# A change to a kernel

A Trainium2 kernel in raw Bass. Each change is traced through the code before it is run; then its result is given, and at the end why.

## The inputs

From the reference program:

~~~python
D_MODEL = 1024
BATCH = 1
SEQ = 1024
DEPTH = 1
DEC_BATCH = 8
DEC_SEQ = 4
PAST_LEN = 1024
PAGE_SIZE = 128
A_HEADS = 8
A_HEAD_DIM = 64
A_ROT_DIM = A_HEAD_DIM // 4
A_PATTERNS = ((128, 1), (512, 4), (2048, 16))
A_MAX_WINDOW = 2048
A_WIDTH = A_HEADS * A_HEAD_DIM
B_HEADS = 8
B_NOPE_DIM = 64
B_ROPE_DIM = 32
B_V_DIM = 64
B_Q_LORA = 384
B_KV_LORA = 256
D_FF = 4 * D_MODEL
PLE_DIM = 256
ROPE_THETA = 500000.0
RMS_EPS = 1e-6
Q_BLOCK = 128
IN_SPLITS = (A_WIDTH, A_WIDTH, A_WIDTH, B_Q_LORA, B_KV_LORA, B_ROPE_DIM, D_MODEL, D_MODEL)
D_IN = sum(IN_SPLITS)
kernel_name = 'hybrid_dilated_mla_decoder_step'
_drawn_inputs = setup_inputs
def setup_inputs(seed: int = 0) -> dict:
    key = jax.random.key(seed)
    ks = jax.random.split(key, 26)
    n_pages = PAST_LEN // PAGE_SIZE
    n_used = DEC_BATCH * n_pages
    n_phys = (5 * n_used + 3) // 4
    wb = min(A_MAX_WINDOW, PAST_LEN)
    f32 = jnp.float32
    def nrm(k, shape, scale=1.0):
        return jax.random.normal(k, shape, f32) * scale
    def gain(k, shape):
        return 1.0 + 0.05 * jax.random.normal(k, shape, f32)
    page_table = jax.random.permutation(ks[6], n_phys)[:n_used].reshape(DEC_BATCH, n_pages).astype(jnp.int32)
    return {
        'x_prompt': nrm(ks[0], (BATCH, SEQ, D_MODEL)),
        'x_sample': nrm(ks[1], (DEC_BATCH, DEC_SEQ, D_MODEL)),
        'cache_win_k': nrm(ks[2], (DEPTH, DEC_BATCH, wb, A_HEADS, A_HEAD_DIM)),
        'cache_win_v': nrm(ks[3], (DEPTH, DEC_BATCH, wb, A_HEADS, A_HEAD_DIM)),
        'cache_ckv': nrm(ks[4], (DEPTH, n_phys, PAGE_SIZE, B_KV_LORA)),
        'cache_kpe': nrm(ks[5], (DEPTH, n_phys, PAGE_SIZE, B_ROPE_DIM)),
        'page_table': page_table,
        'p_prompt': nrm(ks[7], (DEPTH, BATCH, SEQ, PLE_DIM)),
        'p_sample': nrm(ks[8], (DEPTH, DEC_BATCH, DEC_SEQ, PLE_DIM)),
        'g_mix': gain(ks[9], (DEPTH, D_MODEL)),
        'w_in': nrm(ks[10], (DEPTH, D_MODEL, D_IN), D_MODEL ** -0.5),
        'g_q': gain(ks[11], (DEPTH, B_Q_LORA)),
        'w_uq': nrm(ks[12], (DEPTH, B_Q_LORA, B_HEADS * (B_NOPE_DIM + B_ROPE_DIM)), B_Q_LORA ** -0.5),
        'g_kv': gain(ks[13], (DEPTH, B_KV_LORA)),
        'w_uk': nrm(ks[14], (DEPTH, B_KV_LORA, B_HEADS, B_NOPE_DIM), B_KV_LORA ** -0.5),
        'w_uv': nrm(ks[15], (DEPTH, B_KV_LORA, B_HEADS, B_V_DIM), B_KV_LORA ** -0.5),
        'w_oa': nrm(ks[16], (DEPTH, A_WIDTH, D_MODEL), A_WIDTH ** -0.5),
        'w_ob': nrm(ks[17], (DEPTH, B_HEADS * B_V_DIM, D_MODEL), (B_HEADS * B_V_DIM) ** -0.5),
        'w_o': nrm(ks[18], (DEPTH, D_MODEL, D_MODEL), D_MODEL ** -0.5),
        'g_ffn': gain(ks[19], (DEPTH, D_MODEL)),
        'w_up': nrm(ks[20], (DEPTH, D_MODEL, D_FF), D_MODEL ** -0.5),
        'w_down': nrm(ks[21], (DEPTH, D_FF, D_MODEL), D_FF ** -0.5),
        'g_ple': gain(ks[22], (DEPTH, D_MODEL)),
        'w_ple_gate': nrm(ks[23], (DEPTH, D_MODEL, D_MODEL), D_MODEL ** -0.5),
        'w_ple': nrm(ks[24], (DEPTH, PLE_DIM, D_MODEL), PLE_DIM ** -0.5),
        'g_final': gain(ks[25], (D_MODEL,)),
    }
def setup_inputs(seed=0):
    import zlib
    import numpy as np
    out = dict(_drawn_inputs(seed))
    spreads = {}
    factors = {'cache_kpe': 3.624, 'g_q': 8.0, 'g_ple': 22.136}
    for name, (base, spread) in spreads.items():
        noise = np.random.default_rng([zlib.crc32(name.encode()), seed]).standard_normal(out[name].shape)
        drawn = base * np.exp(spread * noise) if base else spread * noise
        out[name] = __import__('jax').numpy.asarray(drawn.astype(out[name].dtype))
    for name, factor in factors.items():
        out[name] = (out[name] * factor).astype(out[name].dtype)
    return out
~~~

## The kernel

This version passes the check below. Parts that the changes do not touch are left out, as marked.

~~~python
import itertools
from contextlib import ExitStack
import numpy as np
import concourse.bass as bass
from concourse import mybir
F32 = mybir.dt.float32
F32R = mybir.dt.float32r
I32 = mybir.dt.int32
ALU = mybir.AluOpType
ACT = mybir.ActivationFunctionType
P = 128
D = 1024
SEQ = 1024
NSEQ, TDEC = 8, 4
NS = NSEQ * TDEC
T = SEQ + NS
NT = SEQ // P + 1
ROWS = [P] * (NT - 1) + [NS]
NCH = 3
CH = T // NCH
# ... lines 21 to 25 left out
BH = E + RD
# ... lines 27 to 44 left out
R2 = R1 + 2 * KD * T * BYTES
RW = R2 + 2 * KD * T * BYTES
RX = RW + 6 * KD * P * BYTES
RM = RX + KD * T * BYTES
# ... lines 49 to 59 left out
class Program:
    def __init__(self, nc, io):
# ... lines 62 to 97 left out
        self.y_prompt = io["y_prompt"]
        self.y_sample = io["y_sample"]
# ... lines 100 to 107 left out
def build(nc, io):
    with ExitStack() as ctx:
# ... lines 110 to 115 left out
        g.bank = ctx.enter_context(nc.psum_tensor("bank", [P, 8, 512], F32))
        dram = lambda name, shape: nc.dram_tensor(name, shape, F32, kind="Internal").ap()
        g.xt_d = dram("xt_d", (P, KD, T))
        g.p_t_d = dram("p_t_d", (P, 2, T))
        g.gate_d = dram("gate_d", (2, KD, P, T))
        g.q_d = dram("q_d", (T, H * E))
        g.k_d = dram("k_d", (T, H * E))
        g.v_d = dram("v_d", (T, H * E))
# ... lines 124 to 128 left out
        g.rstd_bc = room("rstd_bc", [P, T])
# ... lines 130 to 132 left out
        g.sq = room("tail_square", [P, CH])
        g.root = room("lat_root", [P, 2, NT])
        g.w_loaded = [ctx.enter_context(nc.semaphore(f"w_loaded{j}")) for j in range(2)]
        g.w_hi, g.w_split, g.full, g.free = (
            ctx.enter_context(nc.semaphore(n)) for n in ("w_hi", "w_split", "full", "free"))
# ... lines 138 to 140 left out
        g.h_hi = room("h_hi", [P, KD, T], F32R)
        g.h_lo = room("h_lo", [P, KD, T], F32R)
# ... lines 143 to 147 left out
        g.qb_t = room("qb_t", [P, H, T])
# ... lines 149 to 153 left out
        g.ckv_t = room("ckv_t", [P, 2, T])
# ... lines 155 to 168 left out
        g.o_hi = room("o_hi", [P, KD, T], F32R)
        g.o_lo = room("o_lo", [P, KD, T], F32R)
# ... lines 171 to 192 left out
def project_natural(g):
# ... lines 194 to 227 left out
    (consts, x_squared, tr, t_copied, hg_ready, hi_done, lo_done, stat_ready, rstd_ready, diag_ready, bc_full,
     bc_got, gain_in, gain_t, set_up, got_gain, p_full, p_got, rstd8_set) = map(g.sem, (
         "consts", "x_squared", "tr", "t_copied", "hg_ready", "hi_done", "lo_done", "stat_ready", "rstd_ready",
         "diag_ready", "bc_full", "bc_got", "gain_in", "gain_t", "set_up", "got_gain", "p_full", "p_got", "rstd8_set"))
# ... lines 232 to 253 left out
    with nc.Block() as block:
        @block.sync
        def _(sp):
            def load_x(t):
# ... lines 258 to 261 left out
                sp.dma_start(x_nat[:ROWS[t], t % 3, :], src).then_inc(x_in[t % 3], 16)
            def load_p(t):
# ... lines 264 to 266 left out
                sp.dma_start(p_nat[:ROWS[t], t % 2, :], src).then_inc(p_in[t % 2], 16)
# ... lines 268 to 277 left out
            for n, gain in enumerate((g.g_mix, g.g_ffn, g.g_ple, g.g_final)):
# ... lines 279 to 286 left out
            for t in range(NT):
                sp.wait_ge(t_copied, 2 * t + 2)
                toks = slice(t * P, t * P + ROWS[t])
                sp.dma_start(g.xt_d[:, :, toks], x_t[:, t % 2, :, :ROWS[t]]).then_inc(x_out[t % 2], 16)
# ... lines 291 to 301 left out
            for t in range(NT):
                sp.wait_ge(p_got, t + 1)
                toks = slice(t * P, t * P + ROWS[t])
                sp.dma_start(g.p_t_d[:, :, toks], p_t[:, t % 2, :, :ROWS[t]]).then_inc(p_out[t % 2], 16)
# ... lines 306 to 314 left out
            for t in range(NT):
                r = ROWS[t]
                sp.wait_ge(normed, t + 1)
                sp.wait_ge(turned, t + 1)
                for out, new, part in ((g.ckv_prompt, g.ckv_sample, slice(0, KL)), (g.kpe_prompt, g.kpe_sample, slice(KL, KL + RD))):
                    dst = out[0, 0, t * P:(t + 1) * P, :] if t < NT - 1 else new[0].rearrange("n t c -> (n t) c")
                    sp.dma_start(dst, g.ckv[:r, t, part]).then_inc(lat_out, 16)
# ... lines 322 to 326 left out
        def _(pool):
            for n in range(2 * NT):
                t, half = divmod(n, 2)
                pool.wait_ge(hi_done, n + 1)
                where = (slice(None), slice(4 * half, 4 * half + 4), slice(t * P, t * P + ROWS[t]))
                pool.tensor_tensor(g.h_lo[where], hg[:, n % 2, :, :ROWS[t]], g.h_hi[where].bitcast(F32),
# ... lines 333 to 350 left out
        def _(pe):
            def turn_x(t):
                pe.wait_ge(x_in[t % 3], 16 * (t // 3 + 1))
                for half in range(2):
# ... lines 355 to 357 left out
                    for k in range(4):
                        at = (4 * half + k) * P
                        last = pe.transpose(g.bank[:, 4 + n % 2, k * P:k * P + ROWS[t]],
                                            x_nat[:ROWS[t], t % 3, at:at + P], g.ident[:ROWS[t], :ROWS[t]])
                    last.then_inc(tr, 1)
            def product(s):
# ... lines 364 to 371 left out
                toks = slice(t * P, t * P + ROWS[t])
                out = g.bank[:ROWS[t], s % 4, :n]
# ... lines 374 to 391 left out
            for t in range(NT):
                r = ROWS[t]
# ... lines 394 to 397 left out
                if t >= 6:
                    pe.wait_ge(bc_got, 1)
# ... lines 400 to 413 left out
        def _(act):
# ... lines 415 to 424 left out
            def take(s):
                b, t = steps[s]
                r, n = ROWS[t], BLK_COLS[b][1]
# ... lines 428 to 458 left out
            for t in range(NT):
# ... lines 460 to 462 left out
                act.activation(square[:ROWS[t], :], x_nat[:ROWS[t], t % 3, :], ACT.Square,
                               accum_out=stat[:ROWS[t], t:t + 1]).then_inc(x_squared, 1)
                for half in range(2):
                    n = 2 * t + half
                    act.wait_ge(hg_ready, n + 1)
                    act.activation(g.h_hi[:, 4 * half:4 * half + 4, t * P:t * P + ROWS[t]], hg[:, n % 2, :, :ROWS[t]],
# ... lines 469 to 474 left out
            for s in range(NT - 4, 5 * NT):
# ... lines 476 to 483 left out
                if 2 * NT <= s < 3 * NT:
                    t = s - 2 * NT
                    for which, (x, w) in enumerate(((g.cq, QL), (g.ckv, KL))):
                        if t or which:
                            act.wait_ge(squared, 2 * t + which)
                        act.activation(lat_square[:ROWS[t], :w], x[:ROWS[t], t, :w], ACT.Square,
                                       accum_out=lat_stat[:ROWS[t], which, t:t + 1]).then_inc(squared, 1)
        @block.vector
        def _(dve):
# ... lines 493 to 498 left out
            for t in range(NT):
                for half in range(2):
                    n = 2 * t + half
                    r = ROWS[t]
# ... lines 503 to 518 left out
            for t in range(NT):
                r = ROWS[t]
# ... lines 521 to 523 left out
                if t % 3 == 2:
                    dve.wait_ge(bc_full, t + 1)
                    at, w = (t - 2) * P, 2 * P + r
                    dve.tensor_copy(g.rstd_bc[:, at:at + w], g.bank[:, 6 + t // 3 % 2, :w]).then_inc(bc_got, 1)
# ... lines 528 to 535 left out
            for m, (b, t) in enumerate(stored):
                if b == 4:
                    break
                r = ROWS[t]
# ... lines 540 to 566 left out
def multiply_chunk(pe, g, bank, j, c, ks, act_hi, act_lo, signal=1):
    out = g.bank[:, bank, :CH]
    cols = slice(c * CH, (c + 1) * CH)
    for n, (kw, ka) in enumerate(ks):
# ... lines 571 to 585 left out
def in_pairs(eng, n, body, peel=True):
# ... lines 587 to 590 left out
def first(i):
    return isinstance(i, int) and i == 0
START = [3 + 11 * s // 2 for s in range(NSEQ)]
TURNS = SK + 2
def samples_at(n):
    return [(s, n - at) for s, at in enumerate(START) if 0 <= n - at <= 6]
def project_gates(g):
    nc = g.nc
    room = Room(nc, g.gate_split_at + KD * 512 * BYTES, g.room_kept)
    scaled = room("gt_scaled", [P, 2, CH])
    gate = room("gate_out", [P, 2, T])
# ... lines 602 to 630 left out
    dst = g.gate_d.rearrange("a k p t -> (a k) p t")
# ... lines 632 to 634 left out
    before = lambda n, odd: len(range(odd, n, 2))
# ... lines 636 to 660 left out
    with nc.Block() as block:
# ... lines 662 to 790 left out
        def _(dve):
# ... lines 792 to 829 left out
            for n in range(n_chunks):
# ... lines 831 to 834 left out
                dve.tensor_tensor(scaled[:, n % 2, :], g.bank[:, c, :CH], g.rstd_bc[:, c * CH:(c + 1) * CH], ALU.mult).then_inc(g.free, 1)
# ... lines 836 to 850 left out
        def _(act):
# ... lines 852 to 856 left out
            for n in range(n_chunks):
# ... lines 858 to 862 left out
                act.activation(gate[:, j, c * CH:(c + 1) * CH], scaled[:, n % 2, :], ACT.Sigmoid).then_inc(gate_ready, 1)
                if c == NCH - 1:
                    act.wait_ge(gate_ready, n + 1)
                    act.dma_start(dst[m], gate[:, j, :]).then_inc(gate_out[j], 16)
# ... lines 867 to 874 left out
def load_latent_weights(g, sp):
    for k in range(3):
        src = g.w_uq[0, k * P:(k + 1) * P, :].rearrange("p (a two e) -> p a two e", two=2, e=BH)
        dst = g.w_uq_sb[:, k, :].rearrange("p (a e) -> p a e", e=2 * BH)
        sp.dma_start(dst[:, :, :BH], src[:, :, 0, :]).then_inc(g.l_in, 16)
        sp.dma_start(dst[:, :, BH:BH + RD], src[:, :, 1, E:]).then_inc(g.l_in, 16)
        sp.dma_start(dst[:, :, BH + RD:], src[:, :, 1, :E]).then_inc(g.l_in, 16)
# ... lines 882 to 887 left out
QW = 2 * E + 3 * RD
# ... lines 889 to 894 left out
def project_latents(g):
# ... lines 896 to 916 left out
    with nc.Block() as block:
# ... lines 918 to 924 left out
        def _(pool):
            pool.memset(q_nat[:, :, :].rearrange("p b (a e) -> p b a e", e=QW)[:, :, :, BH:P], 0.0).then_inc(clear, 1)
            for t in range(NT):
                r = ROWS[t]
# ... lines 929 to 951 left out
        def _(pe):
            def turn_queries_latent(t):
                r = ROWS[t]
# ... lines 955 to 959 left out
            def turn_keys_latent(t):
                r = ROWS[t]
# ... lines 962 to 971 left out
            def queries(t):
                r = ROWS[t]
# ... lines 974 to 988 left out
            def turn_queries(t):
                r = ROWS[t]
# ... lines 991 to 1059 left out
        def _(act):
            def high_query_weights(k):
                act.activation(uq_hi[:, k, :], g.w_uq_sb[:, k, :], ACT.Copy).then_inc(uq_hi_s, 1)
            def high_latents(t):
                r = ROWS[t]
# ... lines 1065 to 1073 left out
            def turned_out(t):
                r = ROWS[t]
# ... lines 1076 to 1086 left out
            for t in range(NT):
                r = ROWS[t]
                if t + 1 < NT:
                    high_latents(t + 1)
                for half in range(2):
# ... lines 1092 to 1097 left out
                    dst = q_nat[:r, t % 2, :].rearrange("p (a e) -> p a e", e=QW)[:, 2 * half:2 * half + 2, :]
                    src = g.bank[:r, n % 4, :QL].rearrange("p (a e) -> p a e", a=2)
                    act.activation(dst[:, :, :BH], src[:, :, :BH], ACT.Copy, scale=root_q[:r, t:t + 1])
                    act.activation(dst[:, :, P:], src[:, :, BH:], ACT.Copy, scale=root_q[:r, t:t + 1]).then_inc(qg, 1)
# ... lines 1102 to 1114 left out
        def _(dve):
# ... lines 1116 to 1118 left out
            def scale_latents(t):
                r = ROWS[t]
# ... lines 1121 to 1125 left out
            def take_keys(t):
                r = ROWS[t]
# ... lines 1128 to 1137 left out
            def rotate_queries(t):
                r = ROWS[t]
# ... lines 1140 to 1185 left out
def attend_latent(g, ahead):
# ... lines 1187 to 1192 left out
    prob_t = Room(nc, R1, R1 + H // 2 * T * BYTES)("latent_prob_t", [P, 2, 2, NT - 1, P])
# ... lines 1194 to 1361 left out
def attend_window(g, window):
# ... lines 1363 to 1383 left out
    with nc.Block() as block:
# ... lines 1385 to 1405 left out
        def _(pe):
# ... lines 1407 to 1431 left out
            def transposes(s):
                pair, i = steps[s]
                for side in range(2):
# ... lines 1435 to 1437 left out
                    for n, (what, at) in enumerate(turned(i)):
                        last = pe.transpose(g.bank[:, 4 + side, n * P:(n + 1) * P], prob[:, side, s % 3, at:at + P], g.ident[:, :])
                    last.then_inc(t_full, 1)
            def values(s):
# ... lines 1442 to 1450 left out
                for n, (what, c) in enumerate(blocks):
# ... lines 1452 to 1482 left out
        def _(dve):
# ... lines 1484 to 1510 left out
            for s in range(N):
                if s == N // 2:
                    late = (slice(None), slice(0, H // 2), slice(SEQ, T))
# ... lines 1514 to 1546 left out
class CachedPages:
# ... lines 1548 to 1550 left out
    def __init__(self, g):
# ... lines 1552 to 1555 left out
        low = Room(nc, R1 + KD * T * BYTES, R1 + (KD + H // 2) * T * BYTES)
# ... lines 1557 to 1563 left out
        for b in range(2):
            at = g.ckv_t_at + b * T * BYTES
# ... lines 1566 to 1569 left out
        at = s * NPAGE + n
# ... lines 1571 to 1592 left out
def load_cached_window(sp, cache, s, dst, arrived):
    far = cache[0, s, 0:PAST // 2].rearrange("(m r) h e -> m r (h e)", r=16)
    for r in range(4):
        sp.dma_start(dst[32 * r:32 * r + 32, 0, :], far[:, r, :]).then_inc(arrived, 16)
    sp.dma_start(dst[:, 1:, :], cache[0, s, PAST // 2:].rearrange("(a p) h e -> p a (h e)", p=P)).then_inc(arrived, 16)
def attend_latent_sample(g, ahead, window):
# ... lines 1599 to 1601 left out
    room = Room(nc, R1, R1 + H // 2 * T * BYTES)
# ... lines 1603 to 1654 left out
    with nc.Block() as block:
# ... lines 1656 to 1825 left out
        def _(dve):
# ... lines 1827 to 1860 left out
            take_keys(dve.tensor_copy, dve, 7, 1)
            take_result(0)
            largest(1)
            for m in (1, 3):
                take_window(dve.tensor_copy, dve, m)
            invert(1)
            take_probs(dve.tensor_copy, dve, 1, 1)
            take_new(1)
            take_window(dve.tensor_copy, dve, 5)
            take_values(1)
            take_window(dve.tensor_copy, dve, 7)
            take_result(1)
            take_window(dve.tensor_copy, dve, 9)
            dve.wait_ge(uv_full, 1)
            for odd in range(2):
                lo = E * odd
                src = g.bank[lo:lo + E, odd, :P].rearrange("p (a c) -> p a c", a=4)
                place = (slice(lo, lo + E), slice(H // 2, H), slice(SEQ, T))
                dve.tensor_copy(g.o_hi[place], src).then_inc(o_hi_s, 1)
                dve.wait_ge(o_hi_s, odd + 1)
                dve.tensor_tensor(g.o_lo[place], src, g.o_hi[place].bitcast(F32), ALU.subtract)
            for m in (11, 13, 15):
                take_window(dve.tensor_copy, dve, m)
HALF = T // 2
CW = HALF // 2
NP = FF // (2 * P)
Q = 4 * P
PRODUCTS = ("p1", "p2", "p6", "p5", "p7", "p3", "p4")
DOWN = ("d0", "d1", "d2", "d3")
TOKENS = {"p1": 0, "p7": 1, "p6": 2, "p3": 3, "p5": 4, "p2": 5, "p4": 6}
LAST = NP - 1
LATE = (0, 1, 3, 2)
LATE_HIGHS = (0, 1, 3, (5, 0), 2, (6, 0), (6, 1), (5, 1))
# ... lines 1894 to 1900 stand in the diff
TAKES = {True: ("c22+x", "c21+p3", "c22+p5", "c22f", "c21+p5", "c21f", "c12+x", "c12f", "c11+p2", "c11f"),
         False: ("c11+p2", "c11f", "c22+x", "c22f", "c21+z", "c21f", "c12f")}
SUMS = {True: ("t3", "t1", "t2", "t4"), False: ("t1", "t2", "t3", "t4")}
def program_of_products():
    order = [(0, name) for name in ("p1", "p7", "p6", "p3", "p5", "p4", "p2")]
    for i in range(1, LAST):
        order += [(i, name) for name in PRODUCTS[:2] + DOWN + PRODUCTS[2:]]
    order += [(LAST, name) for name in PRODUCTS[:2] + ("d0",) + PRODUCTS[2:]]
    return order + [(LAST, "d1"), (NP, "d0"), (LAST, "d2"), (NP, "d1"), (LAST, "d3"), (NP, "d2"), (NP, "d3")]
ORDER = program_of_products()
ENTRY = {key: n for n, key in enumerate(ORDER)}
ENDS = list(itertools.accumulate(6 if name in DOWN else 1 for _, name in ORDER))
DONE = dict(zip(ORDER, ENDS))
ENDS_OF_CHUNKS = 6 * sum(name in DOWN for _, name in ORDER)
CHUNK = dict(zip(ORDER, itertools.accumulate([0] + [6 if name in DOWN else 0 for _, name in ORDER[:-1]])))
def bank_of(i, name):
    if i == 0:
        return {"p1": 0, "p6": 0, "p4": 0, "p7": 2, "p3": 2, "p5": 4, "p2": 6}[name]
    x = 2 * (i % 2)
    return {"p1": x, "p6": x, "p7": x, "p4": x, "p2": 2 - x, "p5": 4, "p3": 4}[name]
def loads_of(n):
    if n >= 4:
        quad = "w21" if n == 4 else "w22"
        return [(i, quad) for i in range(NP)] + [(NP, "d2" if n == 4 else "d3")]
    j = n % 2
    own, downs = ("w11", "w12")[j], ("d0", "d2") if j == 0 else ("d1", "d3")
    keys = []
    for i in range(NP + 1):
        if i == NP:
            keys += [(NP, ("d0", "d1")[j])] if n >= 2 else []
        elif i % 2 == n // 2:
            keys.append((i, own))
# ... lines 1933 to 1935 left out
QUAD = {key: (n, at) for n in range(6) for at, key in enumerate(loads_of(n))}
# ... lines 1937 to 1954 left out
def run_tail(g):
# ... lines 1956 to 1958 left out
    g.hg, g.tmp = room("f_hg", [P, 2, CH]), room("f_tmp", [P, 2, CH])
    g.gate_in_sb = room("f_gates", [P, 2, 2, CH])
    g.stat, g.root = room("f_stat", [P, NT]), room("y_root", [P, NT])
    room = Room(nc, R2, RW)
    z = (room("z_hi", [P, KD, T], F32R), room("z_lo", [P, KD, T], F32R))
# ... lines 1964 to 1971 left out
    g.a = [(high("a_hi", [P, 2, T], F32R), high("a_lo", [P, 2, T], F32R))]
    room = Room(nc, R2)
    g.a.append((room("a2_hi", [P, 2, T], F32R), room("a2_lo", [P, 2, T], F32R)))
    room = Room(nc, RM)
    g.c = {name: room(name, [P, HALF]) for name in C_NAMES}
    g.squares_of = Room(nc, RM + KD * P * BYTES)("h3_squares", [P, T])
# ... lines 1978 to 1985 left out
    h3 = g.h3 = (room("h3_hi", [P, KD, T], F32R), room("h3_lo", [P, KD, T], F32R))
    room = Room(nc, R2 + NT * P * BYTES)
    g.total = room("final_total", [P, T])
    g.sig = room("ple_sig", [P, 2, CH])
    g.ple_tmp = room("ple_tmp", [P, 2, CH])
    room = Room(nc, R2 + 4 * T * BYTES, R2 + 12 * T * BYTES)
# ... lines 1992 to 1994 left out
    g.p_hi = room("p_hi", [P, 2, T], F32R)
    g.p_t = Room(nc, room.next)("p_t_sb", [P, 2, T])
    g.p_lo = room("p_lo", [P, 2, T], F32R)
    ple_stage = g.ple_stage = Room(nc, RM)("w_stage_ple", [P, 2, KD, P])
    g.ple_hg = Room(nc, RM + 4 * HALF * BYTES)("ple_hg", [P, 2, CH])
    ple_split = g.ple_w = Room(nc, RW, RX)("wu_ple", [P, 2, 3, KD, P], F32R)
    g.x = Room(nc, RX, RM)("x_res", [P, KD, T])
    near, far = Room(nc, R2 + 12 * T * BYTES, RW)("y_near", [P, 4, D]), Room(nc, R1, R2)("y_far", [P, NT - 4, D])
    g.y = [near[:, t, :] if t < 4 else far[:, t - 4, :] for t in range(NT)]
    (g.hg_s, g.hi_s, g.lo_s, g.sq_s, g.acc_s, g.clear_s, g.x_in, g.sum_s, g.stat_s, g.mean_s, g.root_s,
     g.diag_s, g.bc_s, g.bc_got, g.p_in, g.wp_in, g.p_hi_s, g.p_lo_s, g.wp_lo_s, g.sig_s, g.px_s, g.pdone_s, g.y_full) = map(g.sem, (
# ... lines 2006 to 2016 left out
    y_out = [g.sem(f"y_out{j}") for j in range(3)]
    g.parts = 0
    g.squares = 3 * NCH * KD
    g.steps = []
    merge = Step(g, "merge", None, (g.o_hi, g.o_lo), z, per_unit=6)
    out = g.out_step = Step(g, "residual", g.w_o[0], z)
    ple = Step(g, "ple", g.w_ple_gate[0], h3, per_unit=6)
    with nc.Block() as block:
        @block.sync
        def _(sp):
            for st in (merge, out):
                def pair(i, st=st):
                    for j in range(2):
                        sp.wait_ge(g.w_split, i * 2 + st.unit + j - 1)
                        if st.kind == "merge":
                            load_merge_unit(sp, g, i * 2 + j, j)
                            load_residual(sp, g, i * 2 + j - 2)
                        else:
                            sp.dma_start(g.w_stage[:, j], columns(st.w, i * 2 + j)).then_inc(g.w_loaded[j], 16)
                with sp.Fori(1 if st.kind == "merge" else 0, KD // 2) as i:
                    pair(i)
                if st.kind == "merge":
                    for k in range(KD - 2, KD):
                        load_residual(sp, g, k)
            load_mlp(sp, g)
            sp.wait_ge(g.m_done, DONE[LAST, "p4"])
            sp.dma_start(g.wp[:, :, :], g.w_ple[0].rearrange("(k p) c -> p k c", p=P)).then_inc(g.wp_in, 16)
            sp.dma_start(g.p_t[:, :, :], g.p_t_d).then_inc(g.p_in, 16)
            sp.wait_ge(g.a_lo_s, 4 * NP)
            sp.dma_start(ple_stage[:, 0], columns(ple.w, 0)).then_inc(g.w_loaded[0], 16)
            sp.wait_ge(g.acc_s, 2 * NCH * KD)
            sp.dma_start(ple_stage[:, 1], columns(ple.w, 1)).then_inc(g.w_loaded[1], 16)
            with sp.Fori(1, KD // 2) as i:
                for j in range(2):
# ... lines 2051 to 2059 stand in the diff
        @block.gpsimd
        def _(pool):
            def merge_pair(i, st=merge):
                for j in range(2):
                    if not first(i):
                        pool.wait_ge(g.w_loaded[j], (i * 2 + st.turn + 2) * 16)
                        pool.wait_ge(g.full, i * (2 * st.per_unit) + st.chunk - (st.per_unit if j == 0 else 0))
                        split_weights(pool, g, j, i * 2 + st.unit + j + 1)
                    if j == 1:
                        low_parts(pool, g, st, i, 0)
                    elif not first(i):
                        low_parts(pool, g, st, i - 1, 1)
            in_pairs(pool, KD, merge_pair)
            for i in range(KD // 2):
                for j in range(2):
                    low_of_weights(pool, g, j, 2 * i + j)
                    if j == 1:
                        low_of_unit(pool, g, 2 * i)
                    elif i:
                        low_of_unit(pool, g, 2 * i - 1)
                    else:
                        low_parts(pool, g, merge, KD // 2 - 1, 1)
            split_mlp(pool, g)
            split_last(pool, g, ple_stage, ple_split, ple.unit)
            pool.wait_ge(g.stat_s, 4)
            inverse_root(pool, g, g.stat[:, :], g.stat[:, :], 1.0 / D, g.mean_s, 2, g.root_s)
            low_of_gate(pool, g, 1)
            with pool.Fori(1, KD // 2) as i:
                for j in range(2):
                    pool.wait_ge(g.w_loaded[j], (i + ple.turn + 1) * 16)
                    pool.wait_ge(g.full, i * (2 * ple.per_unit) + ple.chunk - (ple.per_unit if j == 0 else 0))
                    split_ple(pool, g, ple_stage, ple_split, j, i * 2 + ple.unit + j + 1)
            for n, tiles in enumerate((slice(0, EARLY), slice(EARLY, NT))):
# ... lines 2093 to 2095 left out
        def _(pe):
            for st in (merge, out):
                def pair(i, st=st):
                    for j in range(2):
                        pe.wait_ge(g.w_split, i * 2 + st.unit + j + 1)
                        for n in range(st.per_unit):
                            c, half = (n // 2, n % 2) if st.kind == "merge" else (n, 0)
                            if first(i) and j == 0 and st.prev and half == 0:
                                pe.wait_ge(g.lo_s, st.part - 2 + c)
                            pe.wait_ge(g.free, i * (2 * st.per_unit) + st.chunk + st.per_unit * j + n - 5)
                            ks = [(4 * half + k, 4 * half + k) for k in range(4)] if st.kind == "merge" else [(k, k) for k in range(KD)]
                            signal = 1
                            if st.kind == "merge" and first(i) and j == 0 and n < 4:
                                if half == 1:
                                    continue
                                signal = 2
                            multiply_chunk(pe, g, (st.per_unit * j + n) % 6, j, c, ks, *st.act, signal=signal)
                in_pairs(pe, KD, pair)
            multiply_mlp(pe, g)
            for m in range(KD - 2):
                embed_unit(pe, g, ple, m)
            embed_last_pair(pe, g, ple)
            write_products(pe, g)
        @block.vector
        def _(dve):
            dve.memset(g.rstd_bc[:, :], 0.0).then_inc(g.clear_s, 1)
            dve.memset(g.stat[:, :], float(D)).then_inc(g.stat_s, 1)
            in_pairs(dve, KD, lambda i: take_merge(dve, g, merge, i))
            dve.wait_ge(g.x_in, 16 * KD)
            dve.wait_ge(g.clear_s, 1)
            for m in range(KD):
                take_output_unit(dve, g, m)
            accumulate_mlp(dve, g)
            dve.wait_ge(g.m_done, ENDS[-1])
# ... lines 2130 to 2137 stand in the diff
            with dve.Fori(1, KD // 2 - 1) as i:
                take_embedding(dve, g, ple, i)
            take_embedding(dve, g, ple, KD // 2 - 1, BY_CHUNK)
            take_y(g, dve, Y_DVE[0])
            dve.wait_ge(g.sum_s, 4)
            dve.tensor_copy(g.stat[:, EARLY:NT - 1], g.bank[:, 7, EARLY:NT - 1])
            dve.tensor_copy(g.stat[:NS, NT - 1:], g.bank[:NS, 7, NT - 1:NT]).then_inc(g.stat_s, 1)
            for t in Y_DVE[1:]:
                take_y(g, dve, t)
        @block.scalar
        def _(act):
            for q in range(2):
                load_gates(act, g, 0, q)
            def merge_pair(i, last=False):
                for q in range(6):
                    act.wait_ge(g.hg_s, i * 6 + merge.part + q + 1)
                    act.activation(chunk_of(z[0], i, q), g.hg[:, q % 2:q % 2 + 1, :], ACT.Copy).then_inc(g.hi_s, 1)
                    if last and q == 2:
                        high_of_weights(act, g, 0)
                    if not (last and q >= 4):
                        load_gates(act, g, i + (q + 2) // 6, (q + 2) % 6, i * 6 + q + 1)
            merge_pair(0)
            with act.Fori(1, KD // 2 - 1) as i:
                merge_pair(i)
            merge_pair(KD // 2 - 1, last=True)
            high_of_weights(act, g, 1)
            for m in range(KD):
                high_of_unit(act, g, m)
            round_mlp(act, g)
            def ple_pair(i, order=IN_TURN):
                def sigmoid(q):
                    act.wait_ge(g.free, i * 12 + ple.chunk + 2 * q + 1)
                    act.activation(g.sig[:, q % 2, :], g.ple_tmp[:, q % 2, :], ACT.Sigmoid).then_inc(g.sig_s, 1)
                def square(q):
                    act.wait_ge(g.px_s, i * 6 + q + 1)
                    act.wait_ge(g.acc_s, i * 6 + 2 * NCH * KD + q)
                    act.activation(g.sq[:, :].unsqueeze(1), chunk_at(g.x, i, order[q]), ACT.Square).then_inc(g.sq_s, 1)
                if first(i):
                    for q in range(3):
                        sigmoid(q)
                    for q in range(3):
                        square(q)
                for q in range(3 if first(i) else 0, 6):
                    sigmoid(q)
                    if order is BY_CHUNK and q == 5:
                        take_y(g, act, 0)
                    square(q)
            ple_pair(0)
            with act.Fori(1, KD // 2 - 1) as i:
                ple_pair(i)
# ... lines 2188 to 2193 stand in the diff
        n = NCH * m + c
        x = g.x[:, m:m + 1, c * CH:(c + 1) * CH]
        bank = (NCH * (m % 2) + c) % 6
        dve.wait_ge(g.full, st.chunk + n + 1)
        dve.tensor_tensor(x, g.bank[:, bank:bank + 1, :CH], x, ALU.add).then_inc(g.free, 1)
        if m < KD - 1 or c < NCH - 1:
            add_square(dve, g, g.rstd_bc, c, n + 1)
        if m == KD - 1 and c == 1:
            sum_weights(dve, g, 0, "t3")
            sum_weights(dve, g, 0, "t1")
    dve.wait_ge(g.free, st.chunk + NCH * (m + 1))
    k = m % 4
    near, far = g.x[:, k, :HALF], g.x[:, k, HALF:]
    if m < 4:
        dve.tensor_tensor(g.k_sum[1][:, k, :], near, far, ALU.subtract).then_inc(g.k_sum_s, 1)
        return
    if m == KD - 1:
        sum_weights(dve, g, 0, "t2")
        sum_weights(dve, g, 0, "t4")
    both = g.c[C_NAMES[k]]
    dve.tensor_tensor(both[:, :], far, g.x[:, m, HALF:], ALU.add).then_inc(g.k_sum_s, 1)
    dve.wait_ge(g.k_sum_s, 3 * m - 7)
    dve.tensor_tensor(g.k_sum[2][:, k, :], both[:, :], near, ALU.subtract).then_inc(g.k_sum_s, 1)
    if m == KD - 1:
        low_of_both(dve, g, 0)
    dve.wait_ge(g.k_sum_s, 3 * m - 6)
    dve.tensor_tensor(g.k_sum[3][:, k, :], g.x[:, m, :HALF], g.k_sum[2][:, k, :], ALU.subtract).then_inc(g.k_sum_s, 1)
def low_of_both(dve, g, k):
    dve.wait_ge(g.late_hi_s, LATE_HIGHS.index(k) + 1)
    dve.tensor_tensor(g.k_lo[4][:, k, :], g.c[C_NAMES[k]][:, :], g.k_hi[4][:, k, :].bitcast(F32), ALU.subtract).then_inc(g.late_lo_dve, 1)
def high_of_both(act, g, k):
    if k == 0:
        act.wait_ge(g.full, g.out_step.chunk + NCH * KD)
    act.wait_ge(g.k_sum_s, 3 * k + 5)
    act.activation(g.k_hi[4][:, k, :], g.c[C_NAMES[k]][:, :], ACT.Copy).then_inc(g.late_hi_s, 1)
def late_part(g, n, half):
    ks, cols = slice(2 * half, 2 * half + 2), {5: slice(0, HALF), 6: slice(HALF, T)}[n]
# ... lines 2231 to 2247 left out
def square_of_chunk(act, g, m, c):
# ... lines 2249 to 2252 left out
    act.activation(g.sq[:, :].unsqueeze(1), g.x[:, m:m + 1, c * CH:(c + 1) * CH], ACT.Square).then_inc(g.sq_s, 1)
# ... lines 2254 to 2364 left out
    n, at = QUAD[i, name]
# ... lines 2366 to 2378 left out
        at = 4 * (int(name[2]) - 1) + k
# ... lines 2380 to 2471 left out
def split_last(pool, g, stage, split, at):
    low_entry(pool, g, LAST, "d1")
    pool.wait_ge(g.taken, takes_until(LAST, "c12f"))
    pool.memset(g.rstd_bc[:, :], 0.0).then_inc(g.clear_s, 1)
# ... lines 2476 to 2496 left out
    s, n, bank = slot_of(i, name), TOKENS[name], bank_of(i, name)
# ... lines 2498 to 2508 left out
def multiply_down(pe, g, i, name):
# ... lines 2510 to 2515 left out
    for q in range(6):
# ... lines 2517 to 2523 left out
        out, cols = g.bank[:, 4 + n % 4, :CH], slice(c * CH, (c + 1) * CH)
# ... lines 2525 to 2529 left out
def multiply_mlp(pe, g):
    st = g.out_step
    for i, name in ORDER:
# ... lines 2533 to 2535 left out
        if i == 0:
# ... lines 2537 to 2545 left out
            elif name == "p3":
                pe.wait_ge(g.free, st.chunk + NCH * KD)
                pe.wait_ge(g.acc_s, NCH * KD)
                sum_features(pe, g, g.rstd_bc, 5)
# ... lines 2550 to 2558 left out
            elif name == "p2":
                pe.wait_ge(g.bc_got, 2)
                pe.wait_ge(g.late_lo_pool, 2)
        elif name == "p1":
            if i == 1:
                pe.wait_ge(g.bc_got, 3)
# ... lines 2565 to 2583 left out
def take(dve, g, i, label):
    at, name = takes_until(i, label), label[:3]
    c = g.c[name][:, :]
    t = int(name[2]) - 1
    rstd = g.rstd_bc[:, t * HALF:(t + 1) * HALF]
    if label[3] == "f":
# ... lines 2590 to 2595 left out
        if i == 0:
            dve.wait_ge(g.bc_got, 3)
# ... lines 2598 to 2610 left out
def add_down(dve, g, i, name, qs=range(6)):
    for q in qs:
        n = CHUNK[i, name] + q
        m, c = 2 * int(name[1]) + q // 3, q % 3
        x = g.x[:, m, c * CH:(c + 1) * CH]
        dve.wait_ge(g.m_done, DONE[i, name] - 5 + q)
        dve.tensor_tensor(x, g.bank[:, 4 + n % 4, :CH], x, ALU.add).then_inc(g.x_added, 1)
def accumulate_mlp(dve, g):
    low_of_last(dve, g, 2)
    add_square(dve, g, g.rstd_bc, NCH - 1, NCH * KD)
# ... lines 2621 to 2631 left out
    take_factors(dve, g, 0, 3, CW)
# ... lines 2633 to 2688 left out
def add_last_squares(dve, g, m):
# ... lines 2690 to 2692 left out
    dve.tensor_tensor(g.rstd_bc[:, :], g.rstd_bc[:, :], g.squares_of[:, :], ALU.add).then_inc(g.acc_s, NCH)
# ... lines 2694 to 2773 left out
        high_quad(act, g, i, "c12")
    act.wait_ge(g.wp_in, 16)
    act.activation(g.wp_hi[:, :, :], g.wp[:, :, :], ACT.Copy).then_inc(g.p_hi_s, 1)
    act.wait_ge(g.p_in, 16)
    act.activation(g.p_hi[:, :, :], g.p_t[:, :, :], ACT.Copy).then_inc(g.p_hi_s, 1)
    high_entry(act, g, NP, "d1")
    for m in range(KD):
        if m == 2:
            high_entry(act, g, LAST, "d3")
            high_entry(act, g, NP, "d2")
        if m == 4:
            high_entry(act, g, NP, "d3")
            act.wait_ge(g.e_ready, ENTRY[LAST, "d3"] + 1)
            high_of_gate(act, g, 0)
        act.wait_ge(g.x_added, CHUNK[NP, f"d{m // 2}"] + m % 2 * 3 + 3)
        act.activation(g.h3[0][:, m, :], g.x[:, m, :], ACT.Copy).then_inc(g.h3_hi_s, 1)
        if m:
            act.wait_ge(g.acc_s, NCH * (KD + m))
        act.activation(g.squares_of[:, :], g.x[:, m, :], ACT.Square).then_inc(g.sq_s, NCH)
    act.wait_ge(g.m_done, ENDS[-1])
    high_of_gate(act, g, 1)
def high_of_gate(act, g, m):
    act.wait_ge(g.w_loaded[m], (g.steps[-1].turn + 1) * 16)
    for k in range(KD):
        part = g.ple_stage[:, m, k, :]
        done = act.activation(part, part, ACT.Copy, scale=g.gains[:, 2, k:k + 1])
    done.then_inc(g.ple_gained, 1)
    act.wait_ge(g.ple_gained, m + 1)
    act.activation(g.ple_w[:, m, 0], g.ple_stage[:, m], ACT.Copy).then_inc(g.w_hi, 1)
def low_of_gate(pool, g, m):
    pool.wait_ge(g.w_hi, g.steps[-1].unit + m + 1 - KD)
    pool.tensor_tensor(g.ple_w[:, m, 1], g.ple_stage[:, m], g.ple_w[:, m, 0].bitcast(F32), ALU.subtract).then_inc(g.w_split, 1)
# ... lines 2806 to 2811 stand in the diff
    eng.wait_ge(g.y_full, t + 1)
    out, src = g.y[t][:r, :], g.bank[:r, 2 * (t % 3):2 * (t % 3) + 2, :].rearrange("p a b -> p (a b)")
    if t in Y_DVE:
        eng.tensor_scalar(out, src, g.root[:r, t:t + 1], None, ALU.mult).then_inc(g.y_got[1], 1)
    else:
        eng.activation(out, src, ACT.Copy, scale=g.root[:r, t:t + 1]).then_inc(g.y_got[0], 1)
def load_merge_unit(sp, g, m, j):
    for half, w in enumerate((g.w_oa, g.w_ob)):
        sp.dma_start(g.w_stage[:, j, 4 * half:4 * half + 4, :], columns(w[0], m)).then_inc(g.w_loaded[j], 16)
def load_residual(sp, g, k):
    part = (slice(None), bass.ds(k, 1), slice(None))
    sp.dma_start(g.x[part], g.xt_d[part]).then_inc(g.x_in, 16)
def chunk_of(x, i, q):
    c = q % 3
    return x[:, bass.ds(i * 2 + q // 3, 1), c * CH:(c + 1) * CH]
def chunk_at(x, i, place):
    return x[:, bass.ds(i * 2 + place[0], 1), place[1] * CH:(place[1] + 1) * CH]
def split_weights(pool, g, j, n):
    one = g.ones[:, 0:1].unsqueeze(2).to_broadcast([P, KD, P])
    pool.tensor_tensor(g.wu_hi[:, j], g.w_stage[:, j], one, ALU.mult).then_inc(g.w_hi, 1)
    pool.wait_ge(g.w_hi, n)
    pool.tensor_tensor(g.wu_lo[:, j], g.w_stage[:, j], g.wu_hi[:, j].bitcast(F32), ALU.subtract).then_inc(g.w_split, 1)
def low_parts(pool, g, st, i, j):
    if not st.out:
        return
    for c in range(NCH):
        q = 3 * j + c
        pool.wait_ge(g.hi_s, i * 6 + st.part + q + 1)
        pool.tensor_tensor(chunk_of(st.out[1], i, q), g.hg[:, q % 2:q % 2 + 1, :], chunk_of(st.out[0], i, q).bitcast(F32),
                           ALU.subtract).then_inc(g.lo_s, 1)
def load_gates(act, g, i, q, free=None):
    if free is not None:
        act.wait_ge(g.hg_s, free)
    c = q % 3
    src = g.gate_d.rearrange("a k p t -> k p a t")[bass.ds(i * 2 + q // 3, 1), :, :, c * CH:(c + 1) * CH]
    act.dma_start(g.gate_in_sb[:, q % 2], src.rearrange("k p a t -> p (k a) t")).then_inc(g.gates_in[q % 2], 16)
def take_merge(dve, g, st, i):
    for q in range(6):
        dve.wait_ge(g.gates_in[q % 2], (i * 3 + q // 2 + 1) * 16)
        for half in range(2):
            n = 2 * q + half
            dve.wait_ge(g.full, i * 12 + st.chunk + n + 1)
            if half == 0 and not (first(i) and q == 0):
                dve.wait_ge(g.hg_s, i * 6 + q)
            dve.tensor_tensor(g.tmp[:, half, :], g.bank[:, n % 6, :CH], g.gate_in_sb[:, q % 2, half, :], ALU.mult).then_inc(g.free, 1)
        dve.wait_ge(g.free, i * 12 + st.chunk + 2 * q + 2)
        if not (first(i) and q < 2):
            dve.wait_ge(g.lo_s, i * 6 + st.part + q - 1)
        dve.tensor_tensor(g.hg[:, q % 2, :], g.tmp[:, 0, :], g.tmp[:, 1, :], ALU.add).then_inc(g.hg_s, 1)
def take_embedding(dve, g, st, i, order=IN_TURN):
    def embed(q):
        c, bank = order[q][1], 2 * (q % 3)
        x = chunk_at(g.x, i, order[q])
        gate, embedding = (3 + q, q) if first(i) and q < 3 else (2 * q, 2 * q + 1)
# ... lines 2866 to 2872 stand in the diff
        dve.wait_ge(g.free, i * 12 + st.chunk + 2 * q + 2)
        dve.tensor_tensor(x, x, g.ple_hg[:, q % 2:q % 2 + 1, :], ALU.add).then_inc(g.px_s, 1)
    def account(q):
        x = chunk_at(g.x, i, order[q])
        add_square(dve, g, g.total, order[q][1], i * 6 + st.square + q + 1)
        dve.tensor_scalar(x, x, g.gains[:, 3, bass.ds(i * 2 + order[q][0], 1)], None, ALU.mult).then_inc(g.pdone_s, 1)
    if first(i):
        for q in range(3):
            embed(q)
        for q in range(3):
            account(q)
    for q in range(3 if first(i) else 0, 6):
        if order is BY_CHUNK and q == 5:
            dve.wait_ge(g.stat_s, 5)
            dve.wait_ge(g.sum_s, 3)
            dve.tensor_copy(g.stat[:, :EARLY], g.bank[:, 7, :EARLY]).then_inc(g.stat_s, 1)
        embed(q)
        account(q)
def add_square(dve, g, total, c, at):
    dve.wait_ge(g.sq_s, at)
    cols = slice(c * CH, (c + 1) * CH)
    dve.tensor_tensor(total[:, cols], total[:, cols], g.sq[:, :], ALU.add).then_inc(g.acc_s, 1)
def embed_unit(pe, g, st, m):
    def gate(c, ks=range(KD)):
        if m == 0:
            pe.wait_ge(g.h3_lo_s, min(ks[-1], KD - 2) + 1)
            if ks[-1] == KD - 1:
                pe.wait_ge(g.h3_lo_last, 1)
        if ks[0] == 0:
            pe.wait_ge(g.free, st.chunk + 6 * m + 2 * c - 5)
        out, cols = g.bank[:, 2 * c, :CH], slice(c * CH, (c + 1) * CH)
        for k in ks:
            w, v = g.ple_w[:, m % 2, 0, k], g.ple_w[:, m % 2, 1, k]
# ... lines 2906 to 2911 left out
    def embedding(c):
# ... lines 2913 to 2916 left out
        out = g.bank[:, 2 * c + 1, :CH]
        for k in range(2):
            w, v = g.wp_hi[:, k, m * P:(m + 1) * P], g.wp_lo[:, k, m * P:(m + 1) * P]
            a, b = g.p_hi[:, k, c * CH:(c + 1) * CH], g.p_lo[:, k, c * CH:(c + 1) * CH]
# ... lines 2921 to 2924 left out
    if m == 0:
# ... lines 2926 to 2934 left out
        sum_features(pe, g, g.rstd_bc, 7)
# ... lines 2936 to 2938 left out
        spread_products(pe, g, 1, 2, CH)
# ... lines 2940 to 2944 left out
def embed_last_pair(pe, g, st):
    first_chunk = st.chunk + 6 * (KD - 2)
    def gate(p, ks=range(KD)):
# ... lines 2948 to 2951 left out
        out, cols = g.bank[:, 2 * (p % 3), :CH], slice(c * CH, (c + 1) * CH)
# ... lines 2953 to 2960 left out
    def embedding(p):
        j, c = BY_CHUNK[p]
        m, cols = KD - 2 + j, slice(c * CH, (c + 1) * CH)
        pe.wait_ge(g.free, first_chunk + 2 * p - 4)
        out = g.bank[:, 2 * (p % 3) + 1, :CH]
# ... lines 2966 to 2970 left out
            last = pe.matmul(out, v, a, start=False, stop=k == 1)
        last.then_inc(g.full, 1)
    for p in range(5):
        gate(p)
        embedding(p)
    gate(5, range(4))
    pe.wait_ge(g.acc_s, g.squares - 2)
    sum_features(pe, g, g.total, 7, range(EARLY))
    pe.wait_ge(g.pdone_s, NCH * KD - 2)
    pe.wait_ge(g.free, g.chunks - 4)
    turn_tile(pe, g, 0)
    gate(5, range(4, KD))
    embedding(5)
def spread_products(pe, g, n, bank, at, taken=None):
    pe.wait_ge(g.diag_s, n + 1)
    for b in range(2):
        for t in range(4):
            last = pe.matmul(g.bank[:, 6 + b, t * P:(t + 1) * P], g.ones[:, :], g.diag[n][:, 4 * b + t, :], start=True, stop=True)
        last.then_inc(g.bc_s, 1)
    if taken is not None:
        pe.wait_ge(g.taken, taken)
    pe.matmul(g.bank[:, bank, at:at + NS], g.ones[:NS, :], g.diag[n][:NS, NT - 1, :NS], start=True, stop=True).then_inc(g.bc_s, 1)
def sum_features(pe, g, total, bank=7, tiles=range(NT)):
    for t in tiles:
        last = pe.matmul(g.bank[:ROWS[t], bank, t:t + 1], total[:, t * P:t * P + ROWS[t]], g.ones[:, 0:1], start=True, stop=True)
    last.then_inc(g.sum_s, 1)
def copy_feature_sums(dve, g):
    dve.wait_ge(g.sum_s, 1)
    dve.wait_ge(g.stat_s, 1)
    dve.tensor_copy(g.stat[:, :NT - 1], g.bank[:, 5, :NT - 1])
    dve.tensor_copy(g.stat[:NS, NT - 1:], g.bank[:NS, 5, NT - 1:NT]).then_inc(g.stat_s, 1)
def make_factors(dve, g, n):
    dve.wait_ge(g.root_s, n + 1)
# ... lines 3004 to 3013 stand in the diff
    dve.tensor_copy(g.stat[:, :NT - 1], g.bank[:, 7, :NT - 1])
    dve.tensor_copy(g.stat[:NS, NT - 1:], g.bank[:NS, 7, NT - 1:NT]).then_inc(g.stat_s, 1)
def turn_tile(pe, g, t):
    r = ROWS[t]
    for k in range(KD):
        last = pe.transpose(g.bank[:r, 2 * (t % 3) + k // 4, (k % 4) * P:(k % 4 + 1) * P], g.x[:, k, t * P:t * P + r], g.ident[:, :])
    last.then_inc(g.y_full, 1)
def write_products(pe, g):
    pe.wait_ge(g.free, g.chunks - 2)
    turn_tile(pe, g, 1)
    pe.wait_ge(g.free, g.chunks)
    turn_tile(pe, g, 2)
    wait_y(pe, g, 0)
    turn_tile(pe, g, 3)
    pe.wait_ge(g.acc_s, g.squares)
    sum_features(pe, g, g.total, 7, range(EARLY, NT))
    pe.wait_ge(g.pdone_s, NCH * KD)
    for t in range(4, NT):
        wait_y(pe, g, t - 3)
        turn_tile(pe, g, t)
_INS = ["x_prompt", "x_sample", "cache_win_k", "cache_win_v", "cache_ckv", "cache_kpe", "page_table", "p_prompt",
        "p_sample", "g_mix", "w_in", "g_q", "w_uq", "g_kv", "w_uk", "w_uv", "w_oa", "w_ob", "w_o", "g_ffn", "w_up",
        "w_down", "g_ple", "w_ple_gate", "w_ple", "g_final"]
_OUTS = {
    "y_prompt": (1, SEQ, D), "y_sample": (NSEQ, TDEC, D),
    "win_k_prompt": (1, 1, SEQ, H, E), "win_v_prompt": (1, 1, SEQ, H, E),
    "ckv_prompt": (1, 1, SEQ, KL), "kpe_prompt": (1, 1, SEQ, RD),
    "win_k_sample": (1, NSEQ, PAST + TDEC, H, E), "win_v_sample": (1, NSEQ, PAST + TDEC, H, E),
    "ckv_sample": (1, NSEQ, TDEC, KL), "kpe_sample": (1, NSEQ, TDEC, RD),
}
def _log_count(dist):
    count = sum(((dist >= 0) & (dist <= w) & (dist % d == 0)).astype(np.float32) for w, d in PATTERNS)
    return np.where(count > 0, np.log(np.maximum(count, 1)), NEG).astype(np.float32)
# ... lines 3047 to 3079 left out
~~~

## The check

Each version is built for the chip and then run in the instruction-level simulator with its race detector on. The run must end, and the outputs must be finite and agree with the reference within bounds. A version can fail by a data race, a semaphore race, a deadlock, NaN or inf, wrong values, a read of memory that it has not written, or a refusal by the build. The simulator fills memory that was never written with NaN and refuses most reads of bytes that still belong to an earlier tile.

## Change 1, to the kernel above

~~~diff
--- before.py
+++ after.py
@@ -1894,7 +1894,8 @@
 IN_TURN = tuple((q // 3, q % 3) for q in range(6))
 BY_CHUNK = ((0, 0), (0, 1), (1, 0), (1, 1), (0, 2), (1, 2))
 EARLY = 5
-Y_ACT, Y_DVE = (0, 2, 3, 5, 7), (1, 4, 6, 8)
+Y_ACT, Y_DVE = (0, 1, 3, 5, 7), (2, 4, 6, 8)
+SENT_BY_ACT = (5, 7)
 C_NAMES = ("c11", "c12", "c21", "c22")
 QUADS = {True: ("c22", "c21", "c12", "c11"), False: ("c11", "c22", "c21", "c12")}
 COPIES = {True: ("c11", "c12", "c22", "c21"), False: ("c11", "c21", "c22")}
@@ -2051,9 +2052,8 @@
                     sp.wait_ge(g.w_split, i * 2 + ple.unit + j - 1)
                     sp.dma_start(ple_stage[:, j], columns(ple.w, i * 2 + j)).then_inc(g.w_loaded[j], 16)
             for t in range(NT):
-                wait_y(sp, g, t)
-                dst = g.y_prompt[0, t * P:(t + 1) * P, :] if t < NT - 1 else g.y_sample.rearrange("s t d -> (s t) d")
-                sp.dma_start(dst, g.y[t][:ROWS[t], :]).then_inc(y_out[t % 3], 16)
+                if t not in SENT_BY_ACT:
+                    send_y(sp, g, t, y_out)
             for j in range(3):
                 sp.wait_ge(y_out[j], 16 * len(range(j, NT, 3)))
             sp.wait_ge(g.copied, 16 * 2 * NSEQ)
@@ -2130,8 +2130,7 @@
             dve.memset(g.total[:, :], 0.0).then_inc(g.clear_s, 1)
             copy_sums(dve, g, 2)
             make_factors(dve, g, 1)
-            take_factors(dve, g, 1, 2, CH)
-            dve.wait_ge(g.bc_got, 6)
+            take_factor(dve, g, 1, 0, 2, CH)
             dve.wait_ge(g.clear_s, 3)
             dve.memset(g.stat[:, :], float(D)).then_inc(g.stat_s, 1)
             take_embedding(dve, g, ple, 0)
@@ -2188,6 +2187,8 @@
             ple_pair(KD // 2 - 1, BY_CHUNK)
             for t in Y_ACT[1:]:
                 take_y(g, act, t)
+                if t in SENT_BY_ACT:
+                    send_y(act, g, t, y_out)
 def take_output_unit(dve, g, m):
     st = g.out_step
     for c in range(NCH):
@@ -2806,6 +2807,10 @@
 def wait_y(eng, g, t):
     taken = Y_DVE if t in Y_DVE else Y_ACT
     eng.wait_ge(g.y_got[t in Y_DVE], taken.index(t) + 1)
+def send_y(eng, g, t, out):
+    wait_y(eng, g, t)
+    dst = g.y_prompt[0, t * P:(t + 1) * P, :] if t < NT - 1 else g.y_sample.rearrange("s t d -> (s t) d")
+    eng.dma_start(dst, g.y[t][:ROWS[t], :]).then_inc(out[t % 3], 16)
 def take_y(g, eng, t):
     r = ROWS[t]
     eng.wait_ge(g.root_s, 3 if t < EARLY else 4)
@@ -2866,7 +2871,11 @@
         dve.wait_ge(g.full, i * 12 + st.chunk + gate + 1)
         if q >= 2 or not first(i):
             dve.wait_ge(g.sig_s, i * 6 + q - 1)
+        if first(i) and q < 3:
+            dve.wait_ge(g.bc_got, 4 + q)
         dve.tensor_tensor(g.ple_tmp[:, q % 2, :], g.bank[:, bank, :CH], g.rstd_bc[:, c * CH:(c + 1) * CH], ALU.mult).then_inc(g.free, 1)
+        if first(i) and q < 2:
+            take_factor(dve, g, 1, q + 1, 2, CH)
         dve.wait_ge(g.full, i * 12 + st.chunk + embedding + 1)
         dve.wait_ge(g.sig_s, i * 6 + q + 1)
         dve.tensor_tensor(g.ple_hg[:, q % 2, :], g.bank[:, bank + 1, :CH], g.sig[:, q % 2, :], ALU.mult).then_inc(g.free, 1)
@@ -3004,10 +3013,13 @@
     shape = [P, NT, P]
     dve.tensor_tensor(g.diag[n][:, :, :], g.ident[:, :].unsqueeze(1).to_broadcast(shape),
                       g.stat[:, :].unsqueeze(2).to_broadcast(shape), ALU.mult).then_inc(g.diag_s, 1)
+def take_factor(dve, g, n, b, third, at):
+    bank, first_col, a, z = ((6, 0, 0, 512), (7, 0, 512, 1024), (third, at, 1024, T))[b]
+    dve.wait_ge(g.bc_s, 3 * n + b + 1)
+    dve.tensor_copy(g.rstd_bc[:, a:z], g.bank[:, bank, first_col:first_col + z - a]).then_inc(g.bc_got, 1)
 def take_factors(dve, g, n, third, at):
-    for b, (bank, first_col, a, z) in enumerate(((6, 0, 0, 512), (7, 0, 512, 1024), (third, at, 1024, T))):
-        dve.wait_ge(g.bc_s, 3 * n + b + 1)
-        dve.tensor_copy(g.rstd_bc[:, a:z], g.bank[:, bank, first_col:first_col + z - a]).then_inc(g.bc_got, 1)
+    for b in range(3):
+        take_factor(dve, g, n, b, third, at)
 def copy_sums(dve, g, n):
     dve.wait_ge(g.stat_s, 2 * n - 1)
     dve.wait_ge(g.sum_s, n)
~~~

### Trace

**Step 1. Hunks in order.**
- Constants: `Y_ACT` becomes (0, 1, 3, 5, 7), `Y_DVE` becomes (2, 4, 6, 8), and `SENT_BY_ACT` (5, 7) is new.
- Sync: the output loop skips tiles 5 and 7 and calls `send_y` for the rest, using `y_out[t % 3]` and `y_got`.
- Vector: `take_factors(dve, g, 1, 2, CH)` and `wait_ge(g.bc_got, 6)` become one `take_factor(dve, g, 1, 0, 2, CH)`.
- Scalar: after `take_y` for 5 and 7 it calls `send_y`.
- `send_y` is a new function holding the old loop body.
- `embed`: waits `bc_got >= 4 + q` for q = 0, 1, 2 of the first pair, and takes factors 1 and 2 after the gate products of q = 0 and q = 1. Banks 7 and 2, `rstd_bc`, `bc_s`, `free`.
- `take_factor` is split out; `take_factors` loops over it.

**Step 2. Tile ownership.** Tile t uses banks `2 * (t % 3)` and the next one: tile 1 banks 2–3, tile 2 banks 4–5, tile 3 banks 0–1. PE turns 1, then 2, then does `wait_y(pe, g, 0)` and turns 3. For t = 4 it waits for tile 1 (`y_got[0] >= 2`), for 5 on tile 2 (`y_got[1] >= 1`), for 6 on tile 3 (`y_got[0] >= 3`), for 7 on tile 4 (`y_got[1] >= 2`), for 8 on tile 5 (`y_got[0] >= 4`). Each wait names the taker and its position in that engine's order, so bank reuse is covered.

**Step 3. Can the new ownership deadlock?** DVE now takes tile 2 before `wait_ge(g.sum_s, 4)`. Tile 2 needs `y_full >= 3`, and PE turns it after `free >= g.chunks`, which DVE reached inside `take_embedding`. It needs `root_s >= 3`, since 2 < `EARLY`; the EARLY sums were copied at q == 5. PE then needs tile 0 from ACT, taken inside ACT's last `ple_pair`. ACT takes tile 1 after that pair, with `y_full >= 2`. No cycle appears.

**Step 4. Output DMAs from two queues.** ACT waits `y_got[0] >= 4` before sending tile 5 and `>= 5` before tile 7, so its own write is complete. Tile 5 adds 16 to `y_out[2]`, tile 7 to `y_out[1]`. Sync's only wait on each is 48, the total of three DMAs: (0,3,6), (1,4,7), (2,5,8). The Trainium skill page on DMA warns that intermediate counts do not identify a DMA; here only the full total is awaited, so mixing queues leaves no ambiguity. Plain DMAs already start from ACT in `load_gates`. Destination rows are disjoint.

**Step 5. Does `memset(g.stat)` outrun readers?** The removed `bc_got >= 6` stood before it. `make_factors` reads `stat` into `diag[1]`. PE waits `diag_s >= 2` before spreading, and DVE waits `bc_s >= 4` in the remaining `take_factor`. That chain orders the diag read before the memset. The pool's use of `stat` precedes `root_s >= 2`, awaited in `make_factors`.

**Step 6. Are the factor columns written before use?** CH = 352. Embed 0 reads `rstd_bc[:, 0:352]`, from factor 0 (0–511), after `bc_got >= 4`. Embed 1 reads 352–703, from factors 0 and 1, after `>= 5`. Embed 2 reads 704–1055, from factors 1 and 2 (1024–1055), after `>= 6`. Later pairs follow. Values are right, and the copies write columns disjoint from the immediately earlier reads.

**Step 7. Bank 2 holds two things.** The third factor sits at bank 2, columns 352–383. Gate c = 1 also uses bank 2, columns 0–351: `out, cols = g.bank[:, 2 * c, :CH]`. Before the change DVE finished all three copies and waited `bc_got >= 6` before the first `embed`, hence before it released any gate bank. What is the order now?

For q = 1, `bank = 2 * (q % 3)` = 2. DVE runs:
- the `tensor_tensor` reading `g.bank[:, 2, :CH]`, with `.then_inc(g.free, 1)`;
- then `take_factor(dve, g, 1, 2, 2, CH)`, whose `tensor_copy` reads `g.bank[:, 2, 352:384]`.

`free` counts from `st.chunk`: embed 0 gate +1, embed 0 embedding +2, embed 1 gate +3. So +3 is posted before the copy of the third factor.

**Step 8. Who acts on +3?** PE, in `embed_unit` with m = 1, c = 1, waits `free >= st.chunk + 6 * 1 + 2 * 1 - 5` = `st.chunk + 3`. That is met by the very instruction in front of the copy. PE may then write bank 2, columns 0–351, over 128 partitions while DVE still reads columns 352–383 of bank 2. No printed PE wait names `bc_got >= 6`. Data bytes do not overlap, so the factor value survives, but the Trainium skill on PSUM states that TensorE writing and VectorE reading one bank × quadrant collide even at disjoint columns, and that ordering must be by bank. This is an unordered bank conflict.

**Step 9. Does some other wait close it?** For m = 1, PE has unit 1's gate 0 to run before gate 1 if chunks go in order, so in time the 32-column copy would probably finish first. That is timing, not order: of `free`, gate 0 needs only `st.chunk + 1`. Embedding's wait lines are left out; its counterpart in `embed_last_pair` waits only on `free`, with value +2 for the corresponding place. The next DVE increment of `free`, embed 1's embedding at +4, follows the copy, but gate 1 does not require it.

**Step 10. The other end of bank 2.** `spread_products(pe, g, 1, 2, CH)` raises `bc_s` to 5, then writes the third factor into bank 2 with no wait. Embed 1 reads bank 2 having waited only for `bc_s >= 5` through factor 1. Its full wait covers gate 1; the position of the gates relative to the spread is partly left out. If gate 1 ended before the spread, as the bit-clearing `start=True` on bank 2 suggests, this read is also unordered with the third matmul. It is a second, conditional conflict.

**Step 11. Bank 7.** Factor 1 is copied after `bc_s >= 5`; the next printed PE use of bank 7 follows `acc_s >= g.squares - 2`, far behind this copy through DVE's own increments. No conflict.

**Step 12. Weighing.** Output ownership, DMA counts and factor values hold. The copy of factor 2 now comes after bank 2 has been released to PE, and nothing printed orders that copy with unit 1's gate 1. The expected failure is a data race by PSUM bank conflict. The doubt is whether the check reports disjoint columns of one bank when the simulated times do not overlap, or whether an omitted line supplies a `bc_got` wait.

Verdict before the run: it fails with a data race (chance of passing: 36 in 100).

### Result

The version failed with a data race.

~~~text
PsumBankConflict: PSUM bank conflict (core 0): DVE READ(bank) and the earlier PE WRITE(bank) both use PSUM bank 2, partitions 0-31, and nothing orders them: the earlier instruction is PE instruction #11488 and engine DVE is only synchronized with PE instructions through #11487.
Prior Instruction I-20236 :  PE Matmult out=[dt.float32@bank_set+1376:[[4096, 128], [1, 32]]] in=[dt.float32@f_diag1_12527_set+1024:[[1152, 32], [1, 32]], dt.float32@ones_50_set:[[128, 32], [1, 128]]] start_tensor_calc=True stop_tensor_calc=True tile_size=(32, 128) tile_position=(0, 0)  update:S[t_bc]++1
Current Instruction I-22867 : DVE TensorTensor wait:S[t_bc_got]>=5 out=[dt.float32@ple_tmp_12556_set+352:[[704, 128], [1, 352]]] in=[dt.float32@bank_set+1024:[[4096, 128], [1, 352]], dt.float32@rstd_bc_53_set+352:[[1056, 128], [1, 352]]] op=AluOpType.mult  update:S[free]++1
~~~

## Trying a fix

Step 10 found it: I-20236 is the third spread into bank 2 (offset 1376, columns 352–383), and I-22867 is embed 1's gate product, waiting only for `bc_got >= 5`. PE #11488 is unawaited. Steps 7–8's other end needs mending too: factor 2 copied before `free` releases bank 2.

~~~diff
--- before.py
+++ after.py
@@ -2872,9 +2872,10 @@
         if q >= 2 or not first(i):
             dve.wait_ge(g.sig_s, i * 6 + q - 1)
-        if first(i) and q < 3:
-            dve.wait_ge(g.bc_got, 4 + q)
+        if first(i) and q < 2:
+            dve.wait_ge(g.bc_got, 4 + 2 * q)
         dve.tensor_tensor(g.ple_tmp[:, q % 2, :], g.bank[:, bank, :CH], g.rstd_bc[:, c * CH:(c + 1) * CH], ALU.mult).then_inc(g.free, 1)
-        if first(i) and q < 2:
-            take_factor(dve, g, 1, q + 1, 2, CH)
+        if first(i) and q == 0:
+            for b in (1, 2):
+                take_factor(dve, g, 1, b, 2, CH)
         dve.wait_ge(g.full, i * 12 + st.chunk + embedding + 1)
         dve.wait_ge(g.sig_s, i * 6 + q + 1)
~~~

Factor 2's copy awaits `bc_s >= 6`, and embed 1 then awaits `bc_got >= 6`, so both ends of bank 2's sharing are ordered. Embed 0 still starts after factor 0. The three `bc_got` increments remain, and no cycle appears because the spread's third matmul has no `taken` wait. Left-out lines of `embed_unit`, the earlier `memset(g.stat)` and the new output queue could still hide a second fault, but their printed counts hold. Chance of passing: 87 in 100.

The patched version passed the check.

The run confirms that both edits together clear the reported conflict; neither was tested alone, the late copy of factor 2 was never reported, and the patched version was not run on a chip. The cause's "waiting only for `bc_got >= 5`" is too narrow: embed 1 also waits for `full` at `st.chunk + 5`. This is a real cure. It gives up only the third factor's separate turn after q = 1; embed 0's gate product still goes ahead of factors 1 and 2.

## Why change 1 failed

The message decides the case by bank, whatever the columns. The Trainium skill's PSUM page says the same for the chip: a TensorE write and a VectorE read in one bank × quadrant collide even at disjoint columns, giving an error and wrong reads if they overlap in time (not run). Before the change, `take_factors` waited `bc_s >= 6`, and `bc_got >= 6` followed, before any `embed`.

The trace in hindsight. Step 10 holds the reported pair. It was ranked second and rested partly on left-out lines about gate order; the message settles that the full wait did not cover the third product.

Steps 7–9 lead with another pair: the late copy against unit 1's gate 1, released at `st.chunk + 3`. The arithmetic recounts correctly, but the run stopped earlier, so that pair was not reported. The patched version lacks it: both copies precede q = 0's embedding product, hence the +3 increment. Step 9 lacked the embedding's wait lines.

Step 10 decides the case, and it holds. Step 8 is right that the order must be by bank, but its clause that the factor value survives does not follow from disjoint bytes: on the chip a read that collides with a TensorE write in the same bank and quadrant can return wrong data.

To carry over. When one wait for several PSUM products is split into waits per consumer, check each consumer against every product written to the bank and quadrants it reads, not only against the columns it needs. Check also which bank releases now precede a moved copy.
